# A change to a kernel

A Trainium2 kernel in raw Bass for eight cores. Each change is traced through the code before it is run; then its result is given, and at the end why.

## The inputs

From the reference program:

~~~python
D_MODEL = 1024
BATCH = 8
SEQ = 8192
DEPTH = 2
DEC_BATCH = 32
DEC_SEQ = 64
PAST_LEN = 4096
CHUNK = 64
MLP_CHUNK = 128
HEAD_DIM = 64
D_A = 512
N_HEADS_A = D_A // HEAD_DIM
D_B = 256
POOL_WINDOWS = (2, 4, 8, 16)
N_POOL_GROUPS = len(POOL_WINDOWS)
POOL_GROUP_DIM = D_B // N_POOL_GROUPS
POOL_STATE = max(POOL_WINDOWS) - 1
D_C = 256
N_HEADS_C = D_C // HEAD_DIM
CONV_W = 3
D_MIX = D_A + D_B + D_C
D_IN = 2 * D_A + D_B + 3 * D_C
D_FF = -(-8 * D_MODEL // (3 * 256)) * 256
ALPHA = (2 * DEPTH) ** 0.25
BETA = (8 * DEPTH) ** -0.25
LN_EPS = 1e-5
kernel_name = 'hybrid_stream_gmlp_pool_shortconv_step'
def setup_inputs(seed: int = 0) -> dict:
    key = jax.random.key(seed)
    ks = jax.random.split(key, 24)
    f32 = jnp.float32
    nrm = lambda k, shp, sc: jax.random.normal(k, shp, f32) * sc
    return {
        'x_prompt': nrm(ks[0], (BATCH, SEQ, D_MODEL), 1.0),
        'x_sample': nrm(ks[1], (DEC_BATCH, DEC_SEQ, D_MODEL), 1.0),
        'state_pool': nrm(ks[2], (DEPTH, DEC_BATCH, POOL_STATE, D_B), 1.0),
        'state_conv': nrm(ks[3], (DEPTH, DEC_BATCH, CONV_W - 1, D_C), 1.0),
        'ln_mix_g': 1.0 + nrm(ks[4], (DEPTH, D_MODEL), 0.02),
        'ln_mix_b': nrm(ks[5], (DEPTH, D_MODEL), 0.02),
        'w_in': nrm(ks[6], (DEPTH, D_MODEL, D_IN), D_MODEL ** -0.5),
        'v_norm_g': 1.0 + nrm(ks[7], (DEPTH, D_A), 0.02),
        'v_norm_b': nrm(ks[8], (DEPTH, D_A), 0.02),
        'w_spatial': nrm(ks[9], (DEPTH, N_HEADS_A, MLP_CHUNK, MLP_CHUNK), MLP_CHUNK ** -0.5),
        'b_spatial': 1.0 + nrm(ks[10], (DEPTH, N_HEADS_A, MLP_CHUNK), 0.02),
        'w_pool': nrm(ks[11], (DEPTH, N_POOL_GROUPS, POOL_GROUP_DIM, POOL_GROUP_DIM), POOL_GROUP_DIM ** -0.5),
        'pool_scale': 1.0 + nrm(ks[12], (DEPTH, D_B), 0.1),
        'conv_w': nrm(ks[13], (DEPTH, CONV_W, D_C), CONV_W ** -0.5),
        'w_out': nrm(ks[14], (DEPTH, D_MIX, D_MODEL), BETA * D_MIX ** -0.5),
        'ln_ffn_g': 1.0 + nrm(ks[15], (DEPTH, D_MODEL), 0.02),
        'ln_ffn_b': nrm(ks[16], (DEPTH, D_MODEL), 0.02),
        'w_gate': nrm(ks[17], (DEPTH, D_MODEL, D_FF), D_MODEL ** -0.5),
        'w_up': nrm(ks[18], (DEPTH, D_MODEL, D_FF), D_MODEL ** -0.5),
        'w_down': nrm(ks[19], (DEPTH, D_FF, D_MODEL), BETA * D_FF ** -0.5),
    }
~~~

## The kernel

This version passes the check below. Parts that the changes do not touch are left out, as marked.

~~~python
import bisect
import collections
import contextlib
import numpy as np
import concourse.bass as bass
import concourse.mybir as mybir
from concourse.bass_utils import run_bass_kernel_spmd
F32 = mybir.dt.float32
BF16 = mybir.dt.bfloat16
F16 = mybir.dt.float16
AF = mybir.ActivationFunctionType
ALU = mybir.AluOpType
D = 1024
DFF = 2816
NK = 8
NFC = 22
NFP = 11
ALPHA = float(4 ** 0.25)
EPS = 1e-5
NSLOT = 12
GFIRST = 4
NIN, NIO, NDNU = 16, 24, 42
# ... lines 23 to 28 left out
P_GM, P_BM, P_GF, P_BF, P_PS, P_CW, P_VG, P_VB = 0, 8, 16, 24, 32, 34, 40, 44
P_LAYER = 48
# ... lines 31 to 40 left out
class Sched:
# ... lines 42 to 48 left out
    def add(self, eng, fn, reads=(), writes=(), dma_chan=None):
        op = _Op(eng, fn, dma_chan is not None, dma_chan)
        op.idx = self.n
        self.n += 1
        deps = {}
        res = self.res
        def dep(o, raw):
            if (not o.is_dma) and (not op.is_dma) and o.eng == op.eng and op.eng == "pe":
                return
            deps[o.idx] = o
        for k in reads:
            st = res.get(k)
            if st is None:
                st = res[k] = [{}, {}]
            for o in st[0].values():
                dep(o, True)
        for k in writes:
            st = res.get(k)
            if st is None:
                st = res[k] = [{}, {}]
            for o in st[1].values():
                dep(o, False)
            for o in st[0].values():
                dep(o, False)
        tok = ("dma", dma_chan) if op.is_dma else eng
        for k in reads:
            res[k][1][tok] = op
        for k in writes:
            st = res[k]
            if st[1]:
                st[0] = {tok: op}
                st[1] = {}
            else:
                st[0][tok] = op
        op.deps = list(deps.values())
        if op.is_dma:
            c = self.chan_count.get(dma_chan, 0) + 1
            self.chan_count[dma_chan] = c
            op.sig = c
        self.ops[eng].append(op)
        return op
# ... lines 90 to 129 left out
    def emit(self, final_wait_eng="sp"):
# ... lines 131 to 144 left out
        with contextlib.ExitStack() as st:
            esem = {e: st.enter_context(nc.semaphore("s_" + e)) for e in self.ENGS}
# ... lines 147 to 174 left out
class Bg:
    def __init__(self):
        self.tasks = []
        self.credit = 0.0
        self.now = 0.0
    def add(self, task):
        self.tasks.append(task)
    def _step(self):
        task = self.tasks[0]
        kind, cost, fn = task.steps.pop(0)
        if kind != "p":
            fn()
        if not task.steps:
            self.tasks.pop(0)
    def advance(self, pe_us, dve_us, kinds="daA"):
        self.now += pe_us
        self.credit = max(min(self.credit + pe_us - dve_us, 2.0), -6.0)
        left = {k: 1 for k in kinds}
        while self.tasks:
            task = self.tasks[0]
            kind, cost, fn = task.steps[0]
            if kind == "p":
                if task.until is None:
                    task.until = self.now + cost
                if self.now < task.until:
                    return
                task.until = None
            elif kind != "x":
                if not left.get(kind):
                    return
                if kind == "d":
                    if self.credit <= 0:
                        return
                    self.credit -= cost
                left[kind] -= 1
            self._step()
    def finish(self, task):
        while task.steps:
            self._step()
class Task:
    def __init__(self, steps):
        self.steps = steps
        self.until = None
def build(npt):
    W = widths(npt)
# ... lines 220 to 222 left out
    def din(name, shape):
        return nc.dram_tensor(name, shape, F32, kind="ExternalInput").ap()
    def dout(name, shape):
        return nc.dram_tensor(name, shape, F32, kind="ExternalOutput").ap()
# ... lines 227 to 231 left out
    wiof = din("wiof", [2, NIO, 128, 1024])
    wsf = din("wsf", [2, 33, 2, 128, 1024])
    wst = din("wst", [2, 128, 8, 128])
    bsp = din("bsp", [2, 2, 4, 128])
    wpl = din("wpl", [2, 64, 4, 64])
    cst = din("cst", [128, 34])
    yp = dout("yp", [nt, 128, NK, 512])
    o_pool_p = dout("o_pool_p", [2, 128, 2, 15])
    o_pool_s = dout("o_pool_s", [2, 128, 2, 60])
    o_conv_p = dout("o_conv_p", [2, 128, 2, 2])
    o_conv_s = dout("o_conv_s", [2, 128, 2, 8])
    o_v = dout("o_v", [2, 256, 512])
    wio = nc.dram_tensor("wio", [2, NIO, 128, 1024], BF16).ap()
    wgu = nc.dram_tensor("wgu", [2, NFP, 7, 128, 1024], F16).ap()
    wdn = nc.dram_tensor("wdn", [2, 7, 6, 128, 2, 512], F16).ap()
    rs = nc.dram_tensor("rs", [2, 2, 128, NK, 512], F32).ap()
    mid = nc.dram_tensor("mid", [nt, 128, NK, 512], F32).ap()
# ... lines 249 to 252 left out
    yb = [sb("yA", [128, NK, 512], F32), sb("yB", [128, NK, 512], F32)]
# ... lines 254 to 256 left out
    stg = sb("stg", [128, 8, 512], F16)
    s5 = sb("s5", [128, 2, 512], F32)
    s11 = sb("s11", [128, 2, 512], F32)
    s12 = sb("s12", [128, 2, 512], F32)
# ... lines 261 to 266 left out
    wsP = sb("wsP", [128, 16, 128], BF16)
    bmP = sb("bmP", [128, 8, 128], F32)
    wpbd = sb("wpbd", [128, 4, 128], BF16)
    ones = sb("ones", [128, 128], BF16)
    cst_sb = sb("cst_sb", [128, 34], F32)
    pv = sb("pv", [128, 2 * P_LAYER], F32)
    av = sb("av", [128, 2 * P_LAYER], F32)
    a0 = sb("a0", [128, 2], F32)
    epst = sb("epst", [128, 1], F32)
    ptail = sb("ptail", [128, 2, 2, 15], F32)
    ctail = sb("ctail", [128, 2, 2, 2], F32)
    vst = sb("vst", [128, 4, 6], F32)
    vmv = sb("vmv", [128, 4, 2], F32)
    vrs = sb("vrs", [128, 4], F32)
# ... lines 281 to 287 stand in the diff
    def alloc(seed=0):
        assert banks
        for _ in range(len(banks)):
            b = banks.popleft()
            if width[b] >= seed:
                return b
            banks.append(b)
        b = banks.popleft()
        S.add("pe", lambda e: e.matmul(ps[:, b, :], lhsT=ones[:], rhs=wsP[:, 0:4, :].rearrange("p a b -> p (a b)"), start=True, stop=True),
              reads=["ones", ("wsP", 0)], writes=[PS(b)])
        wrote(b, 512)
        return b
    def release(b):
        assert b not in banks
        banks.append(b)
    def wrote(b, n):
        width[b] = n
    def PS(b):
        return ("ps", b)
    def hkeys(off, nbytes):
        return [("H", g) for g in range(off // 512, (off + nbytes - 1) // 512 + 1)]
    def hview(off, n, dt):
        size = 4 if dt == F32 else 2
        a = hid[:, off // 2:(off + n * size) // 2]
        return a if dt == F16 else a.bitcast(dt)
    class R:
# ... lines 314 to 319 left out
        def k(self, i):
            return hkeys(self.off + i * self.step, self.step)
        def all(self):
            return hkeys(self.off, self.nbytes)
# ... lines 324 to 326 left out
    def scratch(T, mixed=False):
# ... lines 328 to 336 left out
        c.parts = []
        for c0, n, nseg in ((0, 128, 1), (128, 256, 4)) if mixed else ((0, T, 1),):
# ... lines 339 to 360 left out
    def make_item(p, l):
        it = Item()
        it.p, it.l, it.seq, it.N = p, l, p + l * np_, W[p]
        it.par, N = it.seq % 2, W[p]
        it.tiles = []
# ... lines 366 to 374 left out
        it.x = lambda h, a, b: xtb[it.par][h][:, a:b, 0:N]
        it.XK = lambda h, a, b: [("xt", it.par, h, k) for k in range(a, b)]
        it.t = lambda w, a, b: tx[:, 4 * w + a:4 * w + b, 0:N]
        it.TK = lambda w, a, b: [("T", 4 * w + k) for k in range(a, b)]
        h5 = hid[:].rearrange("p (k s c) -> p k s c", k=NFP, s=5)
        it.h = lambda s, a, b: h5[:, a:b, s, 0:N]
        it.HK = lambda s, a, b: sum([hkeys(k * 5120 + s * 1024, 1024) for k in range(a, b)], [])
        it.yh = lambda h, d: yb[h][:, d, 0:N]
        it.YH = lambda h, d: [("y", h, d)]
# ... lines 384 to 389 left out
    for o in order:
        stg_, who, l = o[:3]
        if stg_ == "in":
            seq += [("io", l, u) for u in range(NIN)]
        elif stg_ == "out":
            seq += [("io", l, u) for u in range(NIN, NIO)]
        elif stg_ == "gu" and item(who, l).seq < PLAIN_GU:
            seq += [("pg", l, fp, q) for fp in range(o[3], o[4]) for q in range(4)]
        elif stg_ == "gu":
            seq += [("gu", l, fp, p) for fp in range(o[3], o[4]) for p in GU_ORDER]
        elif stg_ == "dn" and item(who, l).seq < PLAIN_DN:
            seq += [("pd", l, mh, kh, v) for mh in range(2) for kh, v in plain_order()]
        elif stg_ == "dn":
            seq += [("dn", l, u) for u in range(NDNU)]
# ... lines 404 to 416 stand in the diff
    def emit_load(n):
        kind, l = seq[n][:2]
# ... lines 419 to 434 stand in the diff
                at(n - 6, cast)
            return
        if kind == "io":
            u = seq[n][2]
            dst, src, keys = ring[:, s_, :], wio[l, u], [("wio", l, u)]
        elif kind == "gu":
            fp, p = seq[n][2:]
            dst, src, keys = ring[:, s_, :].bitcast(F16), wgu[l, fp, p], [("wg", l, fp, p)]
        elif kind == "pg":
# ... lines 444 to 446 left out
            S.add("pool", lambda e: e.dma_start(out=ring[:, s_, :].bitcast(F16).rearrange("p (c q) -> p c q", c=2), in_=src),
                  writes=[("ring", s_)], dma_chan=("wp", s_))
            return
        elif kind == "pd":
# ... lines 451 to 454 left out
            S.add("pool", lambda e: e.dma_start(out=ring[:, s_, 0:nc_ * 512].bitcast(F16).rearrange("p (c q) -> p c q", c=nc_), in_=src),
                  writes=[("ring", s_)], dma_chan=("wp", s_))
            return
        else:
# ... lines 459 to 463 left out
            keys = [("wd", l, p, c) for c in range(2 * v, 2 * v + nc_)]
        assert all(k in S.res for k in keys), seq[n]
        S.add("sp", lambda e: e.dma_start(out=dst, in_=src), reads=keys, writes=[("ring", s_)], dma_chan=("w", s_))
    plan = []
    def at(n, fn):
        st["at"] += 1
        bisect.insort(plan, (n, st["at"], fn))
# ... lines 471 to 478 left out
    def unit(kind, i=0):
        n = st["n"] + i
        assert n < st["ld"] and seq[n][0] == kind, (n, seq[n], kind)
        r = ring[:, n % NSLOT, :]
        return (r if kind == "io" else r.bitcast(F16)), ("ring", n % NSLOT)
    def pdma(fn, reads=(), writes=(), eng="sp"):
        st["pr"] += 1
        return S.add(eng, fn, reads=list(reads), writes=list(writes), dma_chan=("pr", st["pr"]))
    def bdma(fn, writes):
        S.add("act", fn, writes=writes, dma_chan="bsp")
    yev = {0: [], 1: []}
    for o in order:
        if o[0] == "out":
            yev[o[3]].append(("io", o[1], o[2]))
        elif o[0] == "dn":
            for h in range(2):
                yev[h].append(("dn", o[1], o[2]))
    def y_load(h, ev, d0, d1):
        kind, p, l = ev
        N, par = W[p], item(p, l).par
        if kind == "io":
            src, rd = (mid[2 * p + h], [("mid", 2 * p + h, d) for d in range(d0, d1)]) if l else (xp[2 * p + h], [])
        else:
            src, rd = rs[par, h], [("rs", par, h, d) for d in range(d0, d1)]
        S.add("sp", lambda e: e.dma_start(out=yb[h][:, d0:d1, 0:N], in_=src[:, d0:d1, 0:N]), reads=rd,
# ... lines 504 to 513 stand in the diff
        return yev[h][i + 1] if i + 1 < len(yev[h]) else None
    def load_xt(tl, l, seen=()):
        src = mid if l else xp
        for k in range(0, NK, 2):
            S.add("pool", lambda e, k=k: e.dma_start(out=tl.xt[:, k:k + 2, :].bitcast(BF16), in_=src[tl.t][:, k:k + 2, 0:tl.T]),
                  reads=[("mid", t, d) for t in ([tl.t] if l else []) + list(seen) for d in range(NK)], writes=tl.XT(k) + tl.XT(k + 1), dma_chan=("xt", tl.par, tl.h, k))
    wsTmp = tx[:, 0:4, :].rearrange("p a b -> p (a b)").bitcast(BF16).rearrange("p (h c) -> p h c", h=16)
    bmTmp = tx[:, 4:8, :].rearrange("p a b -> p (a b)").bitcast(F32).rearrange("p (h c) -> p h c", h=8)
    WST = [[("T", 0), ("T", 1)], [("T", 2), ("T", 3)]]
    BMT = [[("T", 4), ("T", 5)], [("T", 6), ("T", 7)]]
# ... lines 524 to 534 stand in the diff
    S.add("dve", lambda e: e.memset(a0[:, 1:2], 0.0), writes=["a0"])
    S.add("dve", lambda e: e.memset(ptail[:], 0.0), writes=["ptail0", "ptail1"])
    S.add("dve", lambda e: e.memset(ctail[:], 0.0), writes=["ctail0", "ctail1"])
    def first_x(tl, eng):
        for k in range(NK):
            S.add(eng, lambda e, k=k: e.tensor_copy(out=tl.xt[:, k, :].bitcast(BF16), in_=yb[tl.h][:, k, :]),
                  reads=[("y", tl.h, k)], writes=tl.XT(k))
    first_x(PI[0][0].tiles[0], "dve")
# ... lines 543 to 576 stand in the diff
            at(20 + 16 * h, lambda h=h: load_xt(PI[0][1].tiles[h], 0))
    def back(l, c, eng, p0, p1, src, keys, buf=0):
        if c < 22:
            fp, half = c // 2, c % 2
            dst = wgu[l, fp, p0:p1, :, half * 512:(half + 1) * 512].rearrange("c p q -> p c q")
# ... lines 582 to 586 left out
        S.add(eng, lambda e: e.dma_start(out=dst, in_=src), reads=sum(keys, []), writes=wk, dma_chan=("pw", eng, buf, p0))
    def prep(l, c, buf):
        A22, A21, A11, A12, Q2, Q3, Q1, Q4 = range(8)
        ap, K = ((stg, "stg"), (tx, "T"))[buf]
# ... lines 591 to 593 left out
        def add(o, x, y, op):
            S.add("pool", lambda e: e.tensor_tensor(out=ap[:, o, :], in0=ap[:, x, :], in1=ap[:, y, :], op=op),
                  reads=[(K, x), (K, y)], writes=[(K, o)])
        def wb(i, p0, p1):
            back(l, c, "pool", p0, p1, ap[:, i:i + p1 - p0, :], [[(K, q)] for q in range(i, i + p1 - p0)], buf)
# ... lines 599 to 623 left out
    steps = [f for c in range(33) for f in prep(1, c, 0)]
    for i, f in enumerate(steps):
        at(n0 + (n1 - n0) * i // len(steps), f)
    def fold_v_bias(l, var):
        BM = [("bm", l_, v, hh, i) for l_ in range(2) for v in range(2) for hh in range(2) for i in range(2)]
        w, wk = (wsTmp, WST[l] + [("wsTd", l_, g) for l_ in range(2) for g in range(2)]) if var else (wsP[:], [("wsP", l)])
        bm = bmTmp if var else bmP[:]
        for q in range(2):
# ... lines 632 to 636 left out
            for hq in range(4):
                h = 4 * q + hq
                j, hh = h // 2, h % 2
                pr = slice(hh * 64, (hh + 1) * 64)
# ... lines 641 to 649 left out
    def fold_pool(l, d):
        n = st["n"] + d
        s_ = n % NSLOT
# ... lines 653 to 668 left out
    lnt = {0: None, 1: None}
    def stats(tl, which, l, d, first, e2):
        T, s = tl.T, tl.slot
        _, ab, key = residual(which, l)
        y = tl.y(d)
        o2, k2 = (S2[:, s, 0:T], ("S2", s)) if first else (sq[:, d % 2, 0:T], ("sq", d % 2))
        S.add("act", lambda e: e.activation(out=o2, in_=y, func=AF.Square, bias=ab(d)), reads=tl.Y(d) + [key], writes=[k2])
        if first:
            S.add("dve", lambda e: e.tensor_scalar(out=S1[:, s, 0:T], in0=y, scalar1=ab(d), scalar2=None, op0=ALU.add),
                  reads=tl.Y(d) + [key], writes=[("S1", s)])
        else:
            S.add("dve", lambda e: e.scalar_tensor_tensor(out=S1[:, s, 0:T], in0=y, scalar=ab(d), in1=S1[:, s, 0:T], op0=ALU.add, op1=ALU.add),
                  reads=tl.Y(d) + [key, ("S1", s)], writes=[("S1", s)])
            S.add(e2, lambda e: e.tensor_tensor(out=S2[:, s, 0:T], in0=S2[:, s, 0:T], in1=o2, op=ALU.add), reads=[("S2", s), k2], writes=[("S2", s)])
    def ln_task(tl, which, l):
        T, s = tl.T, tl.slot
        _, ab, key = residual(which, l)
        g0 = l * P_LAYER + (P_GM if which == "mix" else P_GF)
        final = which == "ffn"
        bk = {}
        def high():
# ... lines 690 to 693 left out
        def total():
# ... lines 695 to 700 left out
        def mean():
            S.add("act", lambda e: e.activation(out=mu[:, 0:T], in_=ps[:, bk[0], 0:T], func=AF.Copy, scale=1.0 / D), reads=[PS(bk[0])], writes=["mu"])
            S.add("act", lambda e: e.activation(out=rsd[:, 0:T], in_=ps[:, bk[0], 0:T], func=AF.Square, scale=1.0 / D), reads=[PS(bk[0])], writes=["rsd"])
        def var():
            S.add("dve", lambda e: e.scalar_tensor_tensor(out=rsd[:, 0:T], in0=ps[:, bk[1], 0:T], scalar=1.0 / D, in1=rsd[:, 0:T],
                                                          op0=ALU.mult, op1=ALU.subtract), reads=[PS(bk[1]), "rsd"], writes=["rsd"])
# ... lines 707 to 711 left out
        def norm(d):
            y = tl.y(d)
            g = pv[:, g0 + d:g0 + d + 1]
            b_ = pv[:, g0 + 8 + d:g0 + 8 + d + 1]
            def f():
                S.add("dve", lambda e: e.scalar_tensor_tensor(out=y, in0=y, scalar=ab(d), in1=mu[:, 0:T], op0=ALU.add, op1=ALU.subtract),
                      reads=tl.Y(d) + [key, "mu"], writes=tl.Y(d))
                S.add("pool", lambda e: e.tensor_tensor(out=y, in0=y, in1=rsd[:, 0:T], op=ALU.mult), reads=tl.Y(d) + ["rsd"], writes=tl.Y(d))
            def h():
                if final:
                    S.add("act", lambda e: e.activation(out=y, in_=y, func=AF.Identity, scale=g, bias=b_), reads=tl.Y(d) + ["pv"], writes=tl.Y(d))
                else:
                    S.add("act", lambda e: e.activation(out=tl.xt[:, d, 0:T], in_=y, func=AF.Identity, scale=g, bias=b_),
                          reads=tl.Y(d) + ["pv"], writes=tl.XT(d))
# ... lines 726 to 732 stand in the diff
            fs = [norm(d)[i] for d in (2 * k, 2 * k + 1)]
            return lambda: [f() for f in fs]
        put_ = [("d", 1.5 * T / 512, two(k, 0)) for k in range(4)]
        act = [("a", 1.6, two(k, 1)) for k in range(4)]
        nop = ("x", 0.0, lambda: None)
        out, back = [nop] * 4, [nop] * 4
# ... lines 739 to 745 stand in the diff
                out[k] = ("x", 0.0, lambda d=d: y_keep(tl, d - 2, d + 2))
# ... lines 747 to 758 stand in the diff
            S.add("dve", lambda e: e.tensor_tensor(out=out, in0=a, in1=b, op=ALU.subtract), reads=ak + bk, writes=ok)
        for k in range(0, 4, 2):
            def f(k=k):
                op(it.t(0, k, k + 2), it.TK(0, k, k + 2), it.x(1, k, k + 2), it.XK(1, k, k + 2), it.x(0, k, k + 2), it.XK(0, k, k + 2))
                op(it.t(1, k, k + 2), it.TK(1, k, k + 2), it.x(1, 4 + k, 6 + k), it.XK(1, 4 + k, 6 + k), it.t(0, k, k + 2), it.TK(0, k, k + 2))
# ... lines 764 to 766 left out
            steps += [("d", 1.4 * it.N / 512, f), ("d", 1.4 * it.N / 512, g)]
        return Task(steps)
    def stage_in(tl, l):
        T, nch, mixed = tl.T, tl.T // 128, tl.mixed
        c_ = SCM if mixed else SCP[T]
        AE = eng2(tl.it, l, 2)
        pc = l * P_LAYER
        xt = (lambda k, a, b: tl.xt[:, k, a:b].bitcast(BF16))
        first_tile = tl.t == 0 and l == 0
        def own(q):
            if q.sample:
                return c_.ws.ap, c_.ws.all(), c_.bm.ap, c_.bm.all()
            return wsP[:, 8 * l:8 * l + 8, :], [("wsP", l)], bmP[:, 4 * l:4 * l + 4, :], [("bmat", l, 0)]
# ... lines 780 to 783 left out
        def seg(q, ap2d):
            return ap2d.rearrange("p (s q) -> p s q", s=q.nseg)
        def of(q, ap2d):
            return seg(q, ap2d[:, q.c0:q.c0 + q.n])
        def xb(q, j, a, n):
            return seg(q, q.xbuf.ap[:, j, 0:LP(q)])[:, :, a:a + n]
        def zb(q, j, a, n):
            return seg(q, q.zbuf.ap[:, j, 0:LC(q)])[:, :, a:a + n]
# ... lines 792 to 830 left out
        for c in range(nch):
# ... lines 832 to 834 left out
            if mixed and c:
# ... lines 836 to 838 left out
                S.add("dve", lambda e, z=z: e.tensor_tensor(out=z, in0=z, in1=c_.vrow.ap[:, 0, :], op=ALU.mult),
# ... lines 840 to 842 left out
                S.add("sp", lambda e, c=c, z=z: e.dma_start(out=o_v[l, (c - 1) * 128:c * 128, :], in_=z), reads=zk, dma_chan=("ov", c))
            release(b)
        for q in c_.parts:
            if q.sample:
                for j in range(2):
                    S.add("act", lambda e, q=q, j=j: e.copy(out=xb(q, j, 0, 15), in_=seg(q, c_.st1.ap[:, j, 0:60])), reads=c_.st1.all(), writes=q.xbuf.k(j))
                    S.add("act", lambda e, q=q, j=j: e.copy(out=zb(q, j, 0, 2), in_=seg(q, c_.st2.ap[:, j, 0:8])), reads=c_.st2.all(), writes=q.zbuf.k(j))
            else:
                S.add("act", lambda e, q=q: e.copy(out=q.xbuf.ap[:, :, 0:15], in_=ptail[:, l, :, :]), reads=["ptail%d" % l], writes=q.xbuf.all())
                S.add("act", lambda e, q=q: e.copy(out=q.zbuf.ap[:, :, 0:2], in_=ctail[:, l, :, :]), reads=["ctail%d" % l], writes=q.zbuf.all())
        def fm_group():
            w, wk = unit("io")
            b = alloc()
            for kc in range(NK):
                S.add("pe", lambda e, kc=kc, b=b, w=w: e.matmul(ps[:, b, 0:T], lhsT=w[:, kc * 128:(kc + 1) * 128],
                                                                rhs=xt(kc, 0, T), start=(kc == 0), stop=(kc == 7)),
                      reads=tl.XT(kc) + [wk], writes=[PS(b)])
            wrote(b, T)
# ... lines 861 to 887 stand in the diff
            return q.xbuf.ap[:, j, :], q.pscr.ap[:, 0, :], q.pscr.ap[:, 1, :], q.xbuf.k(j), q.pscr.k(0), q.pscr.k(1)
        def pool_sums(j):
            for q in c_.parts:
                X, A, B, XK, AK, BK = pool_views(q, j)
                n = LP(q)
                S.add(AE, lambda e, X=X, A=A, n=n: e.tensor_tensor(out=A[:, 1:n], in0=X[:, 1:n], in1=X[:, 0:n - 1], op=ALU.add), reads=XK, writes=AK)
                if j == 1:
                    S.add(AE, lambda e, A=A, B=B, n=n: e.tensor_tensor(out=B[:, 3:n], in0=A[:, 3:n], in1=A[:, 1:n - 2], op=ALU.add), reads=AK, writes=BK)
                    S.add(AE, lambda e, A=A, B=B, n=n: e.tensor_tensor(out=A[:, 7:n], in0=B[:, 7:n], in1=B[:, 3:n - 4], op=ALU.add), reads=BK, writes=AK)
        def pool_diff(j):
            for q in c_.parts:
# ... lines 899 to 902 left out
                S.add("dve", lambda e, A=A, B=B, n=n, o=o, w=w: e.scalar_tensor_tensor(out=B[:, o:n], in0=A[:, o - w:n - w], scalar=msk[:, j:j + 1], in1=A[:, o:n],
                                                                                       op0=ALU.mult, op1=ALU.add), reads=AK + ["cst"], writes=BK)
                df = c_.cat.ap[:, 4 + j, :]
                S.add("dve", lambda e, q=q, B=B, n=n, df=df: e.scalar_tensor_tensor(
                    out=of(q, df), in0=seg(q, B[:, 0:n])[:, :, 15:], scalar=rw[:, j:j + 1], in1=xb(q, j, 15, q.seglen),
                    op0=ALU.mult, op1=ALU.subtract), reads=BK + XK + ["cst"], writes=c_.cat.k(4 + j))
# ... lines 909 to 915 left out
        def gate_c(j):
            b = fm_group()
            for q in c_.parts:
                S.add("dve", lambda e, q=q: e.tensor_tensor(out=zb(q, j, 2, q.seglen), in0=zb(q, j, 2, q.seglen), in1=of(q, ps[:, b, :]), op=ALU.mult),
                      reads=[PS(b)] + q.zbuf.k(j), writes=q.zbuf.k(j))
            release(b)
            for q in c_.parts:
                S.add("act", lambda e, q=q: e.activation(out=of(q, c_.ybuf.ap[:, j, :]), in_=zb(q, j, 0, q.seglen), func=AF.Copy, scale=cw(0, j)),
                      reads=q.zbuf.k(j) + ["pv"], writes=c_.ybuf.k(j))
        def conv(j):
            for q in c_.parts:
                yv = of(q, c_.ybuf.ap[:, j, :])
                for k in (1, 2):
                    S.add("dve", lambda e, q=q, k=k, yv=yv: e.scalar_tensor_tensor(out=yv, in0=zb(q, j, k, q.seglen), scalar=cw(k, j), in1=yv, op0=ALU.mult, op1=ALU.add),
                          reads=q.zbuf.k(j) + c_.ybuf.k(j) + ["pv"], writes=c_.ybuf.k(j))
# ... lines 931 to 935 left out
        def spatial(j):
            bz = alloc()
            for q in c_.parts:
                ws, WS, _, _ = own(q)
                for c in range(q.c0 // 128, (q.c0 + q.n) // 128):
                    for hh in range(2):
                        h = 2 * j + hh
                        S.add("pe", lambda e, c=c, hh=hh, h=h, ws=ws: e.matmul(
                            ps[hh * 64:(hh + 1) * 64, bz, c * 128:(c + 1) * 128], lhsT=c_.vn.ap[:, c, h * 64:(h + 1) * 64], rhs=ws[:, h, :],
                            start=(c == 0), stop=(c == nch - 1), skip_group_check=True), reads=c_.vn.k(c) + WS, writes=[PS(bz)])
            wrote(bz, T)
            bu = fm_group()
            zs, zk = c_.zscr.ap[:, j % 2, 0:T], c_.zscr.k(j % 2)
            for q in c_.parts:
                _, _, bm, BM = own(q)
                n = q.n // 128
                cut = lambda a, q=q, n=n: a[:, q.c0:q.c0 + q.n].rearrange("p (c i) -> p c i", c=n)
                S.add("dve", lambda e, cut=cut, bm=bm, n=n: e.scalar_tensor_tensor(
                    out=cut(zs), in0=cut(ps[:, bz, :]), scalar=pv[:, pc + P_VG + j:pc + P_VG + j + 1],
                    in1=bm[:, j:j + 1, :].broadcast_to([128, n, 128]), op0=ALU.mult, op1=ALU.add), reads=[PS(bz), "pv"] + BM, writes=zk)
            release(bz)
            S.add("dve", lambda e: e.tensor_tensor(out=c_.cat.ap[:, j, 0:T], in0=zs, in1=ps[:, bu, 0:T], op=ALU.mult),
                  reads=[PS(bu)] + zk, writes=c_.cat.k(j))
            release(bu)
# ... lines 960 to 1009 stand in the diff
        return "pool" if l or it.p >= first else "dve"
    def first_acc(y, yk, b, n, ag, key):
        S.add("dve", lambda e: e.scalar_tensor_tensor(out=y, in0=y, scalar=ag, in1=ps[:, b, 0:n], op0=ALU.mult, op1=ALU.add),
              reads=[PS(b), key] + yk, writes=yk)
    def next_acc(y, yk, b, n):
        S.add("dve", lambda e: e.tensor_tensor(out=y, in0=y, in1=ps[:, b, 0:n], op=ALU.add), reads=[PS(b)] + yk, writes=yk)
    def stage_out(tl, l):
        T = tl.T
        c_ = SCM if tl.mixed else SCP[T]
        before_acc(tl.slot)
        ag, _, key = residual("mix", l)
        KO = (0, 4, 1, 6, 2, 5, 7, 3)
        e2 = "pool"
# ... lines 1023 to 1026 left out
        def mm(w, wk, b, i):
            k = KO[i]
            S.add("pe", lambda e: e.matmul(ps[:, b, 0:T], lhsT=w[:, k * 128:(k + 1) * 128], rhs=c_.cat.ap[:, k, 0:T], start=(i == 0), stop=(i == 7)),
                  reads=c_.cat.k(k) + [wk], writes=[PS(b)])
        for d in range(NK):
            if d < 2:
                if d == 0:
                    two_ = [unit("io", i) + (alloc(),) for i in range(2)]
# ... lines 1035 to 1039 left out
            else:
                w, wk = unit("io")
                b = alloc()
                if first and d + 1 < NK:
                    fold_pool(l, 1)
                for i in range(8):
                    mm(w, wk, b, i)
            wrote(b, T)
            done()
            if first and d == 1:
# ... lines 1050 to 1056 stand in the diff
        N = it.N
        eh = eng2(it, l)
        sc = N / 512
        plain = it.seq < PLAIN_GU
        if fp0 == 0:
            for tl in it.tiles:
                bg.finish(tl.task)
            if not plain:
                bg.finish(it.ttask)
        def plain_pair(fp):
            s_ = ((s11, "s11"), (s12, "s12"))
            for h in range(2):
                z, zk = s_[h]
                for part in range(2):
                    B = [alloc(), alloc()]
                    for kh in range(2):
                        w, wk = unit("pg", 0 if h else 2 * part + kh)
                        for i in range(2):
                            for k in range(4):
                                o = (k // 2) * 512 + (k % 2) * 256 + i * 128
                                S.add("pe", lambda e, w=w, b=B[i], k=k, o=o, kh=kh, h=h: e.matmul(
                                    ps[:, b, 0:N], lhsT=w[:, o:o + 128], rhs=it.x(h, 4 * kh + k, 4 * kh + k + 1)[:, 0, :],
# ... lines 1079 to 1160 left out
    def hsub(it, o, x, y, a, b, eng="dve"):
# ... lines 1162 to 1166 left out
    def stage_dn_plain(it, l):
        N = it.N
        for tl in it.tiles:
# ... lines 1170 to 1202 left out
        for tl in it.tiles:
            after_acc(tl, "ffn", l)
    def stage_dn(it, l, nxt):
        N = it.N
        sc = N / 512
        e2 = "pool"
        for tl in it.tiles:
# ... lines 1210 to 1220 left out
        for p, src in ((P1, 0), (P2, 2), (P6, 0), (P7, 1), (P4, 2), (P5, 4), (P3, 3)):
# ... lines 1222 to 1227 left out
            for m in range(4):
# ... lines 1229 to 1274 left out
                if e2 == "dve" and p in (P2, P4, P5, P3):
                    dve += 0.7
                yield 2.38 * sc, dve * sc, "" if p == P3 and m > 1 else "daA"
# ... lines 1278 to 1280 left out
    for o in order:
        stg_, p, l = o[:3]
        it = item(p, l)
        if stg_ == "in":
            g = stage_in(it.tiles[o[3]], l)
        elif stg_ == "out":
            g = stage_out(it.tiles[o[3]], l)
        elif stg_ == "gu":
            g = stage_gu(it, l, *o[3:])
        else:
            nxt = item(*o[3]) if o[3] is not None else None
# ... lines 1292 to 1297 stand in the diff
        S.emit(final_wait_eng="sp")
    return nc
def plain_order():
    out = []
# ... lines 1302 to 1309 left out
def stage_order(np_):
# ... lines 1311 to 1313 left out
    def io(x):
# ... lines 1315 to 1352 left out
    return cst
def _pack_io(w_in, w_out):
    out = np.empty((2, NIO, 128, 1024), np.float32)
    for l in range(2):
# ... lines 1357 to 1366 stand in the diff
        out[l, NIN:NIO] = wo.transpose(2, 1, 0, 3).reshape(8, 128, 1024)
    return out
def _pack_products(w_gate, w_up, w_down):
    out = np.empty((2, 33, 2, 128, 2, 512), np.float32)
    for l in range(2):
        for c in range(22):
            fp, half = c // 2, c % 2
            def blk(w, k0):
                v = w[l].reshape(8, 128, NFP, 2, 128)[k0 + 2 * half:k0 + 2 * half + 2, :, fp]
# ... lines 1376 to 1386 left out
def make_in_maps(inputs, n_cores, npt):
# ... lines 1388 to 1393 left out
        for at, a in ((P_GM, f["ln_mix_g"][l]), (P_BM, f["ln_mix_b"][l]), (P_GF, f["ln_ffn_g"][l]), (P_BF, f["ln_ffn_b"][l]),
                      (P_PS, f["pool_scale"][l]), (P_CW, f["conv_w"][l].reshape(-1)), (P_VG, f["v_norm_g"][l]), (P_VB, f["v_norm_b"][l])):
# ... lines 1396 to 1402 left out
    xp, xs, sp, sc = f["x_prompt"], f["x_sample"], f["state_pool"], f["state_conv"]
    maps = []
    W = widths(npt)
# ... lines 1406 to 1422 left out
def gather(results, n_cores, npt):
    W = widths(npt)
# ... lines 1425 to 1438 left out
~~~

## The check

Each version is built for the chip and then run in the instruction-level simulator with its race detector on. The run must end, and the outputs must be finite and agree with the reference within bounds. A version can fail by a data race, a semaphore race, a deadlock, NaN or inf, wrong values, a read of memory that it has not written, or a refusal by the build. The simulator fills memory that was never written with NaN and refuses most reads of bytes that still belong to an earlier tile. The race detector takes semaphore waits and drains, with what follows from them, as order. Queue order serves between TensorE's matmuls and transposes, except in the row-tile case below; on another engine it does not order a compute instruction's write after an earlier compute instruction's read, whatever the distance. It also counts as data races, when nothing orders them, two engines on one PSUM bank and 32-partition quadrant, reads included; two matmuls from different row tiles of one tiling mode into one bank and quadrant; and two Pool instructions in which different Q7 cores both read or both write the same 16 partitions, the cores being counted from each operand's start partition. A wait on an engine's compute instruction covers its earlier compute instructions. Most reads of SBUF or PSUM bytes last written under another tensor's name are refused, padding included.

## Change 1, to the kernel above

~~~diff
--- before.py
+++ after.py
@@ -281,7 +281,7 @@
     vnm = sb("vnm", [128, 4], F32)
     ps = nc.alloc_psum_tensor("ps", [128, 8, 512], F32)
     S = Sched(nc)
-    bg = Bg()
+    bg, bg2 = Bg(), Bg()
     st = {"n": 0, "ld": 0, "pr": 0, "at": 0}
     banks = collections.deque(range(8))
     width = [0] * 8
@@ -404,13 +404,16 @@
     when = [0.0]
     for x in seq:
         when.append(when[-1] + {"io": 1.85, "pg": 3.46, "pd": 3.46}.get(x[0], 1.73))
-    STG32 = [(hview(4096 * i, 1024, F32), hkeys(4096 * i, 4096)) for i in range(4)]
+    STG32 = [(hview(4096 * i, 1024, F32), hkeys(4096 * i, 4096)) for i in range(5)]
     STG32.append((tx[:, 8:12, :].rearrange("p a b -> p (a b)").bitcast(F32), [("T", i) for i in range(8, 12)]))
+    STG32 += [(b[:].rearrange("p a b -> p (a b)"), [(k, 0), (k, 1)]) for b, k in ((s5, "s5"), (s11, "s11"), (s12, "s12"))]
+    STG32 += [(stg[:, 4 * i:4 * i + 4, :].rearrange("p a b -> p (a b)").bitcast(F32), [("stg", 4 * i + q) for q in range(4)]) for i in range(2)]
+    NST = len(STG32)
     def emit_stage32(n):
         if n >= NIO:
             return
-        ap, keys = STG32[n % 5]
-        S.add("sp", lambda e: e.dma_start(out=ap, in_=wiof[0, n]), writes=keys, dma_chan=("s32", n % 5))
+        ap, keys = STG32[n % NST]
+        S.add("sp", lambda e: e.dma_start(out=ap, in_=wiof[0, n]), writes=keys, dma_chan=("s32", n % NST))
     def write_io(l, u, s_):
         S.add("sp", lambda e: e.dma_start(out=wio[l, u], in_=ring[:, s_, :]), reads=[("ring", s_)], writes=[("wio", l, u)],
               dma_chan=("w0", u % 6))
@@ -419,16 +422,16 @@
         s_ = n % NSLOT
         if n < NIO:
             assert seq[n] == ("io", 0, n)
-            ap, keys = STG32[n % 5]
+            ap, keys = STG32[n % NST]
             eng = ("act", "dve", "act", "dve", "pool", "pool", "dve", "pool", "pool", "dve", "pool", "pool")[n] if n < NSLOT else "pool" if n % 3 else "act"
             def cast():
                 if eng == "act":
                     S.add("act", lambda e: e.copy(out=ring[:, s_, :], in_=ap), reads=keys, writes=[("ring", s_)])
                 else:
                     S.add(eng, lambda e: e.tensor_copy(out=ring[:, s_, :], in_=ap), reads=keys, writes=[("ring", s_)])
-                emit_stage32(n + 5)
+                emit_stage32(n + NST)
                 if n < NIN:
-                    write_io(0, n, s_)
+                    at(n + 3, lambda: write_io(0, n, s_))
             if n < NSLOT:
                 cast()
             else:
@@ -504,10 +507,10 @@
               writes=[("y", h, d) for d in range(d0, d1)], dma_chan=("yl", h, d0))
     def y_save(tl, d0, d1):
         par, h = tl.par, tl.h
-        S.add("sp", lambda e: e.dma_start(out=rs[par, h, :, d0:d1, 0:tl.T], in_=yb[h][:, d0:d1, 0:tl.T]),
+        S.add("pool", lambda e: e.dma_start(out=rs[par, h, :, d0:d1, 0:tl.T], in_=yb[h][:, d0:d1, 0:tl.T]),
               reads=[("y", h, d) for d in range(d0, d1)], writes=[("rs", par, h, d) for d in range(d0, d1)], dma_chan=("ysv", par, h, d0))
     def y_keep(tl, d0, d1):
-        S.add("sp", lambda e: e.dma_start(out=mid[tl.t, :, d0:d1, 0:tl.T], in_=yb[tl.h][:, d0:d1, 0:tl.T]),
+        S.add("act", lambda e: e.dma_start(out=mid[tl.t, :, d0:d1, 0:tl.T], in_=yb[tl.h][:, d0:d1, 0:tl.T]),
               reads=[("y", tl.h, d) for d in range(d0, d1)], writes=[("mid", tl.t, d) for d in range(d0, d1)], dma_chan=("yk", tl.it.p % 4, tl.h, d0))
     def y_next(h, ev):
         i = yev[h].index(ev)
@@ -524,11 +527,15 @@
     for n in range(4):
         y_load(0, ("io", 0, 0), 2 * n, 2 * n + 2)
         emit_stage32(n)
-    emit_stage32(4)
+    for n in range(4, NST):
+        emit_stage32(n)
+    S.add("pool", lambda e: e.dma_start(out=wsP[:, 0:8, :], in_=wst[0]), writes=[("wsP", 0)], dma_chan=("ws", 0, 0))
+    S.add("dve", lambda e: e.memset(wpbd[:], 0.0), writes=["wpbd"])
+    for gg in range(2):
+        S.add("pool", lambda e, gg=gg: e.dma_start(out=wpbd[gg * 64:(gg + 1) * 64, :, gg * 64:(gg + 1) * 64], in_=wpl[gg]),
+              reads=["wpbd"], writes=[("wpbdd", gg)], dma_chan=("wp", gg))
     pdma(lambda e: e.dma_start(out=pv[:], in_=pvec), writes=["pv"], eng="act")
     pdma(lambda e: e.dma_start(out=cst_sb[:], in_=cst), writes=["cst"], eng="act")
-    S.add("dve", lambda e: e.memset(wsTmp, 0.0), writes=WST[0] + WST[1])
-    S.add("dve", lambda e: e.memset(wpbd[:], 0.0), writes=["wpbd"])
     S.add("dve", lambda e: e.memset(ones[:], 1.0), writes=["ones"])
     S.add("dve", lambda e: e.memset(epst[:], EPS), writes=["eps"])
     S.add("dve", lambda e: e.memset(a0[:, 0:1], ALPHA), writes=["a0"])
@@ -543,34 +550,40 @@
     for n in range(NSLOT):
         emit_load(n)
     st["ld"] = NSLOT
-    for l in range(2):
-        S.add("pool", lambda e, l=l: e.dma_start(out=wsP[:, 8 * l:8 * l + 8, :], in_=wst[l]), writes=[("wsP", l)], dma_chan=("ws", l, 0))
-    for gg in range(2):
-        S.add("pool", lambda e, gg=gg: e.dma_start(out=wpbd[gg * 64:(gg + 1) * 64, :, gg * 64:(gg + 1) * 64], in_=wpl[gg]),
-              reads=["wpbd"], writes=[("wpbdd", gg)], dma_chan=("wp", gg))
-    for l in range(2):
-        for i in range(2):
-            S.add("dve", lambda e, l=l, i=i: e.tensor_scalar(out=wpbd[:, 2 * l + i, :], in0=wpbd[:, 2 * l + i, :],
-                                                             scalar1=pv[:, l * P_LAYER + P_PS + i:l * P_LAYER + P_PS + i + 1], scalar2=None, op0=ALU.mult),
-                  reads=["pv", "wpbd", ("wpbdd", 0), ("wpbdd", 1)], writes=[("wpsc", l)])
-    for l in range(2):
-        for gg in range(2):
-            S.add("pool", lambda e, l=l, gg=gg: e.dma_start(
-                out=wsTmp[gg * 64:(gg + 1) * 64, 8 * l:8 * l + 8, gg * 64:(gg + 1) * 64], in_=wst[l, 0:64, :, 0:64]),
-                reads=WST[l], writes=[("wsTd", l, gg)], dma_chan="wsT")
-    for l in range(2):
+    def early():
+        for l in range(2):
+            for i in range(2):
+                S.add("dve", lambda e, l=l, i=i: e.tensor_scalar(out=wpbd[:, 2 * l + i, :], in0=wpbd[:, 2 * l + i, :],
+                                                                 scalar1=pv[:, l * P_LAYER + P_PS + i:l * P_LAYER + P_PS + i + 1], scalar2=None, op0=ALU.mult),
+                      reads=["pv", "wpbd", ("wpbdd", 0), ("wpbdd", 1)], writes=[("wpsc", l)])
+        S.add("dve", lambda e: e.tensor_scalar(out=av[:], in0=pv[:], scalar1=ALPHA, scalar2=None, op0=ALU.mult), reads=["pv"], writes=["av"])
+    def bias_rows(l):
         for hh in range(2):
             pr = slice(hh * 64, (hh + 1) * 64)
-            bdma(lambda e, l=l, hh=hh, pr=pr: e.dma_start(
+            bdma(lambda e, hh=hh, pr=pr: e.dma_start(
                 out=bmP[pr, 4 * l:4 * l + 4, :], in_=bsp[l, hh].unsqueeze(0).broadcast_to([64, 4, 128])), writes=[("bm", l, 0, hh, 0)])
-            for half in range(2):
-                bdma(lambda e, l=l, hh=hh, pr=pr, half=half: e.dma_start(
-                    out=bmTmp[pr, 4 * l:4 * l + 4, half * 64:(half + 1) * 64],
-                    in_=bsp[l, hh][:, 0:64].unsqueeze(0).broadcast_to([64, 4, 64])), writes=[("bm", l, 1, hh, half)])
-    S.add("dve", lambda e: e.tensor_scalar(out=av[:], in0=pv[:], scalar1=ALPHA, scalar2=None, op0=ALU.mult), reads=["pv"], writes=["av"])
-    for l in range(2):
-        S.add("dve", lambda e, l=l: e.memset(wsP[64:128, 8 * l:8 * l + 8, 0:64], 0.0), writes=[("wsP", l)])
-    at(6, lambda: y_load(1, ("io", 0, 0), 0, 8))
+    def late():
+        bias_rows(1)
+        S.add("pool", lambda e: e.dma_start(out=wsP[:, 8:16, :], in_=wst[1]), writes=[("wsP", 1)], dma_chan=("ws", 1, 0))
+        S.add("dve", lambda e: e.memset(wsP[64:128, 8:16, 0:64], 0.0), writes=[("wsP", 1)])
+        S.add("dve", lambda e: e.memset(wsTmp, 0.0), writes=WST[0] + WST[1])
+        for l in range(2):
+            for gg in range(2):
+                S.add("pool", lambda e, l=l, gg=gg: e.dma_start(
+                    out=wsTmp[gg * 64:(gg + 1) * 64, 8 * l:8 * l + 8, gg * 64:(gg + 1) * 64], in_=wst[l, 0:64, :, 0:64]),
+                    reads=WST[l], writes=[("wsTd", l, gg)], dma_chan="wsT")
+            for hh in range(2):
+                pr = slice(hh * 64, (hh + 1) * 64)
+                for half in range(2):
+                    bdma(lambda e, l=l, hh=hh, pr=pr, half=half: e.dma_start(
+                        out=bmTmp[pr, 4 * l:4 * l + 4, half * 64:(half + 1) * 64],
+                        in_=bsp[l, hh][:, 0:64].unsqueeze(0).broadcast_to([64, 4, 64])), writes=[("bm", l, 1, hh, half)])
+    bias_rows(0)
+    S.add("dve", lambda e: e.memset(wsP[64:128, 0:8, 0:64], 0.0), writes=[("wsP", 0)])
+    at(10, early)
+    at(NIO + 4, late)
+    for k in range(4):
+        at(12 + 2 * k, lambda k=k: y_load(1, ("io", 0, 0), 2 * k, 2 * k + 2))
     at(18, lambda: first_x(PI[0][0].tiles[1], "pool"))
     if np_ > 1:
         for h in range(2):
@@ -726,7 +739,7 @@
             return f, h
         def put(d0):
             def f():
-                S.add("sp", lambda e: e.dma_start(out=yp[tl.t, :, d0:d0 + 2, 0:T], in_=yb[tl.h][:, d0:d0 + 2, 0:T]),
+                S.add("act", lambda e: e.dma_start(out=yp[tl.t, :, d0:d0 + 2, 0:T], in_=yb[tl.h][:, d0:d0 + 2, 0:T]),
                       reads=tl.Y(d0) + tl.Y(d0 + 1), dma_chan=("y", tl.h, d0))
             return f
         def two(k, i):
@@ -739,7 +752,8 @@
         for k in range(4):
             d = 2 * k
             if not final:
-                out[k] = ("x", 0.0, lambda d=d: y_save(tl, d, d + 2))
+                if k % 2:
+                    out[k] = ("x", 0.0, lambda d=d: y_save(tl, d - 2, d + 2))
             elif l:
                 out[k] = ("x", 0.0, put(d))
             elif k % 2:
@@ -747,12 +761,14 @@
             nx = y_next(tl.h, ("dn" if final else "io", tl.it.p, l))
             if nx:
                 back[k] = ("x", 0.0, lambda d=d: y_load(tl.h, nx, d, d + 2))
-        steps = [("p", 2.0, None), ("a", 1.2, high), ("p", 4.5, None), ("x", 0.0, total), ("p", 1.2, None),
+        last = [] if final else [("a", 0.7, lambda: stats(tl, which, l, NK - 1, False, "pool"))]
+        steps = last + [("p", 2.0, None), ("a", 1.2, high), ("p", 4.5, None), ("x", 0.0, total), ("p", 1.2, None),
                  ("a", 1.2, mean), ("d", 0.7, var), ("A", 2.6, root),
                  put_[0], put_[1], act[0], out[0], put_[2], act[1], out[1], put_[3], act[2], out[2], act[3], out[3]]
-        for k in range(4):
-            steps += [("p", 4.0 if k == 0 else 2.5, None), back[k]]
-        return Task(steps)
+        task = Task(steps)
+        task.after = Task(sum([[("p", 4.0 if k == 0 else 2.5, None), back[k]] for k in range(4)], []))
+        steps.append(("x", 0.0, lambda: bg2.add(task.after)))
+        return task
     def t_task(it):
         steps = []
         def op(out, ok, a, ak, b, bk):
@@ -861,27 +877,36 @@
             done()
             return b
         dt = 1.73 * T / 512
-        for j in range(2):
+        def pool_in(j):
             b = fm_group()
             for q in c_.parts:
-                S.add("act", lambda e, q=q, j=j, b=b: e.copy(out=xb(q, j, 15, q.seglen), in_=of(q, ps[:, b, :])), reads=[PS(b)], writes=q.xbuf.k(j))
+                S.add("act", lambda e, q=q: e.copy(out=xb(q, j, 15, q.seglen), in_=of(q, ps[:, b, :])), reads=[PS(b)], writes=q.xbuf.k(j))
             release(b)
-            yield dt, 0.0
-        for q in c_.parts:
-            if q.sample:
-                for j in range(2):
-                    S.add("act", lambda e, q=q, j=j: e.copy(out=seg(q, c_.so1.ap[:, j, 0:60]), in_=xb(q, j, q.seglen, 15)), reads=q.xbuf.k(j), writes=c_.so1.k(j))
-                S.add("sp", lambda e: e.dma_start(out=o_pool_s[l], in_=c_.so1.ap[:, :, 0:60]), reads=c_.so1.all(), dma_chan="so1")
-            else:
-                S.add("act", lambda e, q=q: e.copy(out=ptail[:, l, :, :], in_=q.xbuf.ap[:, :, q.n:q.n + 15]), reads=q.xbuf.all(), writes=["ptail%d" % l])
-                if mixed:
-                    S.add("sp", lambda e: e.dma_start(out=o_pool_p[l], in_=ptail[:, l, :, :]), reads=["ptail%d" % l], dma_chan="so3")
-        for j in range(2):
+        def conv_in(j):
             b = fm_group()
             for q in c_.parts:
-                S.add("act", lambda e, q=q, j=j, b=b: e.copy(out=zb(q, j, 2, q.seglen), in_=of(q, ps[:, b, :])), reads=[PS(b)], writes=q.zbuf.k(j))
+                S.add("act", lambda e, q=q: e.copy(out=zb(q, j, 2, q.seglen), in_=of(q, ps[:, b, :])), reads=[PS(b)], writes=q.zbuf.k(j))
             release(b)
-            yield dt, 0.0
+        def pool_tail():
+            for q in c_.parts:
+                if q.sample:
+                    for j in range(2):
+                        S.add("act", lambda e, q=q, j=j: e.copy(out=seg(q, c_.so1.ap[:, j, 0:60]), in_=xb(q, j, q.seglen, 15)), reads=q.xbuf.k(j), writes=c_.so1.k(j))
+                    S.add("sp", lambda e: e.dma_start(out=o_pool_s[l], in_=c_.so1.ap[:, :, 0:60]), reads=c_.so1.all(), dma_chan="so1")
+                else:
+                    S.add("act", lambda e, q=q: e.copy(out=ptail[:, l, :, :], in_=q.xbuf.ap[:, :, q.n:q.n + 15]), reads=q.xbuf.all(), writes=["ptail%d" % l])
+                    if mixed:
+                        S.add("sp", lambda e: e.dma_start(out=o_pool_p[l], in_=ptail[:, l, :, :]), reads=["ptail%d" % l], dma_chan="so3")
+        def conv_tail():
+            for q in c_.parts:
+                if q.sample:
+                    for j in range(2):
+                        S.add("act", lambda e, q=q, j=j: e.copy(out=seg(q, c_.so2.ap[:, j, 0:8]), in_=zb(q, j, q.seglen, 2)), reads=q.zbuf.k(j), writes=c_.so2.k(j))
+                    S.add("sp", lambda e: e.dma_start(out=o_conv_s[l], in_=c_.so2.ap[:, :, 0:8]), reads=c_.so2.all(), dma_chan="so2")
+                else:
+                    S.add("act", lambda e, q=q: e.copy(out=ctail[:, l, :, :], in_=q.zbuf.ap[:, :, q.n:q.n + 2]), reads=q.zbuf.all(), writes=["ctail%d" % l])
+                    if mixed:
+                        S.add("sp", lambda e: e.dma_start(out=o_conv_p[l], in_=ctail[:, l, :, :]), reads=["ctail%d" % l], dma_chan="so4")
         rw = cst_sb[:, 0:2]
         msk = cst_sb[:, 2:4]
         def pool_views(q, j):
@@ -960,50 +985,51 @@
         zt = 2.1 * T / 512
         dv = T / 512 * (1.3 if mixed else 1.0)
         ps_ = 0.0 if AE == "pool" else 0.75 * dv
-        pool_sums(0)
+        conv_in(0)
+        yield dt, 0.0
+        gate_c(0)
+        conv(0)
+        yield dt, 2.2 * dv
+        conv_in(1)
+        yield dt, 0.0
+        gate_c(1)
+        conv(1)
+        conv_tail()
+        yield dt, 2.2 * dv
         if first_tile:
             fold_v_bias(0, 0)
-        gate_c(0)
-        yield dt, 0.7 + ps_
         spatial(0)
-        conv(0)
+        yield zt, 1.45 * dv
+        pool_in(0)
+        pool_sums(0)
+        yield dt, ps_
+        spatial(1)
         pool_diff(0)
+        yield zt, 3.0 * dv
+        pool_in(1)
+        pool_tail()
         pool_sums(1)
-        yield zt, 4.6 * dv + 3 * ps_
-        gate_c(1)
-        for q in c_.parts:
-            if q.sample:
-                for j in range(2):
-                    S.add("act", lambda e, q=q, j=j: e.copy(out=seg(q, c_.so2.ap[:, j, 0:8]), in_=zb(q, j, q.seglen, 2)), reads=q.zbuf.k(j), writes=c_.so2.k(j))
-                S.add("sp", lambda e: e.dma_start(out=o_conv_s[l], in_=c_.so2.ap[:, :, 0:8]), reads=c_.so2.all(), dma_chan="so2")
-            else:
-                S.add("act", lambda e, q=q: e.copy(out=ctail[:, l, :, :], in_=q.zbuf.ap[:, :, q.n:q.n + 2]), reads=q.zbuf.all(), writes=["ctail%d" % l])
-                if mixed:
-                    S.add("sp", lambda e: e.dma_start(out=o_conv_p[l], in_=ctail[:, l, :, :]), reads=["ctail%d" % l], dma_chan="so4")
-        yield dt, 0.7
-        spatial(1)
-        conv(1)
-        yield zt, 3.0 * dv
+        yield dt, 3 * ps_
+        spatial(2)
+        yield zt, 1.45 * dv
         gate_b(0)
-        yield dt, 0.7
-        spatial(2)
         pool_diff(1)
-        yield zt, 3.0 * dv
+        yield dt, 2.2 * dv
         gate_b(1)
         yield dt, 0.7
         spatial(3)
         yield zt, 1.45 * dv
-        if tl.t == 1 and l == 0:
+        if tl.t == 2 and l == 0:
             fold_v_bias(1, 0)
             fold_v_bias(0, 1)
             fold_v_bias(1, 1)
     def before_acc(s):
         if lnt[s] is not None:
             bg.finish(lnt[s])
+            bg2.finish(lnt[s].after)
     def after_acc(tl, which, l):
         s = tl.slot
-        if lnt[s] is not None:
-            bg.finish(lnt[s])
+        before_acc(s)
         tl.task = lnt[s] = ln_task(tl, which, l)
         bg.add(tl.task)
     def eng2(it, l, first=1):
@@ -1050,7 +1076,8 @@
                 fold_pool(l, 0)
             first_acc(tl.y(d), tl.Y(d), b, T, ag(d), key)
             release(b)
-            stats(tl, "mix", l, d, d == 0, e2)
+            if d + 1 < NK:
+                stats(tl, "mix", l, d, d == 0, e2)
             yield 1.73 * T / 512, 1.55 * T / 512, "" if d > 5 else "daA"
         after_acc(tl, "mix", l)
     def stage_gu(it, l, fp0, fp1):
@@ -1292,6 +1319,7 @@
             g = stage_dn_plain(it, l) if it.seq < PLAIN_DN else stage_dn(it, l, nxt)
         for place in g:
             bg.advance(*place)
+            bg2.advance(place[0], 0.0, "")
     while bg.tasks:
         bg.finish(bg.tasks[0])
     with nc.allow_non_contiguous_dma(reason="small parameter and state transfers"):
@@ -1357,10 +1385,7 @@
         wi = w_in[l].reshape(8, 128, 2048)
         for u in range(4):
             out[l, u] = wi[2 * u:2 * u + 2, :, 512:1024].transpose(1, 0, 2).reshape(128, 1024)
-        cols = [1024, 1152, 1792, 1920]
-        for c0 in (1536, 1280):
-            for j in range(2):
-                cols += [c0 + 128 * j, 256 * (c0 == 1280) + 128 * j]
+        cols = [1792, 1536, 1920, 1664, 0, 1024, 128, 1152, 256, 1280, 1408, 384]
         for i, c0 in enumerate(cols):
             out[l, 4 + i] = wi[:, :, c0:c0 + 128].transpose(1, 0, 2).reshape(128, 1024)
         wo = w_out[l].reshape(8, 128, 8, 128)
~~~

### Trace

1. Hunks in order.
 - A second queue `bg2`.
 - `STG32` grows from 5 to 11 staging areas (fifth `hid` block, s5, s11, s12, both halves of stg). The modulus becomes `NST`, and `write_io` moves from inside the cast to `at(n + 3, ...)`.
 - `y_save` moves to the pool queue; `y_keep` and `put` to the act queue.
 - Start-up loads are split into an immediate part, `early` at 10 and `late` at 28. `y_load(1)` is split into four at 12, 14, 16, 18.
 - `y_save` is issued once per two k, over four d.
 - The last mix `stats` goes into `ln_task`, and the y reloads go into `task.after` on `bg2`.
 - `stage_in` is reordered, with `fold_v_bias` for the other variants at `tl.t == 2`.
 - `before_acc` and `after_acc` are extended, the main loop advances `bg2`, and `cols` is reordered.

2. Does `cols` match the new unit order? After four v units the stage consumes conv_in(0) 1792, gate_c(0) 1536, conv_in(1) 1920, gate_c(1) 1664, spatial(0) 0, pool_in(0) 1024, spatial(1) 128, pool_in(1) 1152, spatial(2) 256, gate_b(0) 1280, gate_b(1) 1408, spatial(3) 384. The list is 1792, 1536, 1920, 1664, 0, 1024, 128, 1152, 256, 1280, 1408, 384. All twelve agree.

3. Does the reordered `stage_in` keep its data? `conv_tail` reads zbuf after both gates, as before; `conv` writes only ybuf. `pool_tail` reads xbuf after both `pool_in` calls, and the sums write only pscr. pscr is reused by `pool_sums(1)` after `pool_diff(0)`. This closes on the printed order.

4. Do the bias rows share the channel "bsp" dangerously? `bias_rows(0)` gives signals 1 and 2. `fold_v_bias(0, 0)` in tile 0 has the full `BM` list available as its read keys, though its consuming lines are left out. If it reads that list, the later `bdma` writes of those keys are added after it and take a dependency on it through the reader entry. The wait for 32 is then not met by later increments.

5. Constants. `wpbd` is zeroed, then loaded by DMAs that read "wpbd", then scaled in `early` at 10. `av` is also made there. The printed users of the scaled `wpbd` are in the out stage, unit 16 on. `late` at 28 fills the half for layer 1, whose items come after. The wsTmp area in tx now has to live until tile 2; the placement of the layer 0 `prep` calls is left out, so this stays open.

6. Background tasks. `Task(steps)` keeps the list, so the later `steps.append` is part of it. The task's last step adds `task.after` to `bg2`, so `bg2.finish(lnt[s].after)` following `bg.finish` always finds it queued or already done. The saves at k=1 and k=3 cover d 0..3 and 4..7 before the reloads begin. The last stats come before `high`. In the out stage this holds; the dn stages' opening lines are left out. Moving DMAs to act or pool keeps the key dependencies, since `dep` skips only PE pairs.

7. Staging areas. Casts 0..11 are immediate; casts 12..23 run at 6..17. Refills are n=11..23 into areas 11%11=0 up to 23%11=1. s5, s11, s12 are next used in gu, well after unit 24. Block 5 of `hid` is bytes 16384..20479; the scratch offsets are left out.

8. Does the delayed `write_io` still read its own unit? The cast writes `ring[:, s_, :]` with s_ = n % 12, and the save reads the same slot at st["n"] = n + 3. First trips: unit 0 is cast in slot 0 and saved at 3. Load 12 also takes slot 0, but its cast is at 12 - 6 = 6. Since 3 is before 6, units 0..11 are safe: unit 11 is saved at 14 and cast 23 runs at 17.

9. Middle trip: unit 12 is cast in slot 0 at 6, and its save is planned at 15. The slot's next load is 24, also slot 0. `if n < NIO` is false for 24, so it has no deferred cast: `emit_load` adds the SP DMA at once, with `writes=[("ring", s_)]`. Twelve loads are made up front (`st["ld"] = NSLOT`), and one load per consumed unit puts load 24 at the completion of unit 12, st["n"] = 13. The function that does this is among the left-out lines 471 to 478. A lead that fills the twelve slots gives 13, two units before 15. The rest of the plan fits it: load 12 arrives at 1, before its cast at 6.

10. What does the scheduler do with this order? Load 24 reads `("wio", 0, 0)`, written by the save of unit 0 at 3, so its assertion holds. It waits for unit 12's matmuls and overwrites slot 0 with unit 0's weights. The save added at 15 reads key `("ring", 0)`, whose last writer is now load 24. It waits for that load and stores unit 0's block in `wio[0, 12]`. Everything is ordered, so there is no race, and the bytes are written and finite.

11. The last trips are the same. Unit 13: load 25 at 14, save at 16. Unit 14: load 26 at 15, save at 17. Unit 15, slot 3: load 27 at 16, save at 18. So `wio[0, 12..15]` receive v-column blocks 0..3 instead of columns 256, 1280, 1408 and 384. Before the change the save stood directly after the cast and was added before any later load.

12. Who reads these rows? Tile 1's `stage_in` takes units 24..39. Load 36 reads `wio[0, 12]`, is issued around 25, and finds the key present. spatial(2), gate_b(0), gate_b(1) and spatial(3) then multiply by the wrong weights for every layer 0 tile after tile 0. Outputs stay finite and differ widely, since whole projections are replaced.

13. Weighing. The reordered columns, the split queues and the bias channel close, or rest on left-out lines. The delayed save goes wrong in program order on every schedule if loads keep the ring's full lead. The only doubt is the unprinted load trigger, plus the life of wsTmp, which would also show as values. The forecast is finite but wrong outputs.

Verdict before the run: it gives wrong values (chance of passing: 27 in 100).

### Result

The version failed with a semaphore race.

~~~text
SemaphoreRace: SP (I-41655) increments semaphore 153:c48 from 16 to 32 and is not ordered after Pool (I-37942)'s wait for it >= 16, which can be met by SP (I-41648) (incremented it to 16) and also by this update: on hardware the wait may pass after either.
~~~

## Trying a fix

Pool waits for 16 on a channel whose second SP increment is unordered. Saves 1 and 7 share ("w0", 1) and are planned at 4 and 10. Cast 13, on Pool, runs at 7 and writes slot 1, so it waits for save 1. Save 7 needs only cast 7, an earlier Pool instruction. Save 6 is held back by load 23, which waits for cast 12 on act. That load and five saves lie between saves 1 and 7, fitting I-41648 and I-41655. Before the change, saves 0 to 11 preceded cast 12, likely letting a wait count both. `at(n + 3, ...)` set this off; it also saves units 12 to 15 after their slots are reloaded (steps 9 to 11). Saves 0 to 11 must precede position 6, later ones follow their casts; no semaphore is added.

~~~diff
--- before.py
+++ after.py
@@ -431,6 +431,8 @@
                     S.add(eng, lambda e: e.tensor_copy(out=ring[:, s_, :], in_=ap), reads=keys, writes=[("ring", s_)])
                 emit_stage32(n + NST)
-                if n < NIN:
-                    at(n + 3, lambda: write_io(0, n, s_))
+                if n < NSLOT:
+                    at(3 + n // 4, lambda: write_io(0, n, s_))
+                elif n < NIN:
+                    write_io(0, n, s_)
             if n < NSLOT:
                 cast()
~~~

Saves 0 to 11 are added at 3, 4 and 5, still after the start-up loads, so every cast from 6 on sees the same channel counts as in the passing version. Saves 12 to 15 follow their casts at 6 to 9, before loads 24 to 27, which also gives wio its right rows. The semaphore count is unchanged. What remains is the life of wsTmp until tile 2 and the bias channel, both resting on left-out lines. Chance of passing: 70 in 100.

The patched version failed with a semaphore race.

~~~text
SemaphoreRace: Activation (I-26569) waits for semaphore $152 c47 >= 16, which can be met by SP (I-41649) (incremented it to 16) and also by SP (I-41655) (incremented it to 32): on hardware the wait may pass after either.
~~~

### A second try, on top of the first

The first try named the right channel fault, but its patch fell short: cast 12's wait does not count both saves. Saves 0 to 11 now stand in a row, so I-41649 and I-41655, six apart, fit saves 0 and 6 on ("w0", 0). Cast 12 on act, at 6, writes slot 0 and waits for save 0 at 16. Save 6 waits only for cast 6 on dve, whose input was loaded before any save, so nothing puts it after cast 12 or after save 0's increments. Adding it earlier in the program changes only which wait races. The modulus 6 in `write_io` is smaller than the ring's twelve slots. With modulus 12, save 12 is the next on channel 0; it waits for cast 12, which waited for save 0. Units 13 to 15 follow the same chain.

~~~diff
--- before.py
+++ after.py
@@ -417,5 +417,5 @@
     def write_io(l, u, s_):
         S.add("sp", lambda e: e.dma_start(out=wio[l, u], in_=ring[:, s_, :]), reads=[("ring", s_)], writes=[("wio", l, u)],
-              dma_chan=("w0", u % 6))
+              dma_chan=("w0", u % NSLOT))
     def emit_load(n):
         kind, l = seq[n][:2]
~~~

Each of the first twelve saves has its own channel, and a second save on one comes only after the cast that waited for the first, so neither increment can meet the other's wait. Other callers of `write_io` only get finer channels. Six semaphores are added; $152 for c47 leaves about 100 above it, and the channels still to come look like fewer. The life of wsTmp until tile 2 remains unproved and is the larger risk. Chance of passing: 62 in 100.

The patched version passed the check.

The run confirms the two hunks together; the patched version was not run on a chip. `u % NSLOT` cures the race. Saves 1 to 11 lose part of their delay through `3 + n // 4`, which no run shows to be needed, and 12 to 15 lose all of it. Equal channel counts, on which the first forecast rested, did not help: the casts still wait for their own slot's save alone. Its cause's "likely letting a wait count both" was a guess at left-out lines, and the second message still shows 16 with both saves ahead of the cast. Its "`at(n + 3, ...)` set this off" was too narrow, since the race stayed when the saves were moved ahead of the cast. The second forecast's semaphore budget and its other callers of `write_io` were guesses too.

## Why change 1 failed

For a wait for at least a count, an increment that it did not count but that could also meet it must be ordered after the wait or after the increments it counted; the race message states the case where neither holds.

Standing ahead of the cast did not alone protect the kernel before the change: the second run put both saves ahead of the cast again and still raced. What did protect it is likely the staging order. With five areas, cast u + 1 issued load u + 6 on SP behind save u, and save u + 6 waited for the cast of that load. The Trainium skill's page on DMA says that a semaphore increment lands only after every earlier write from its DMA engine. With eleven areas, loads 6 to 10 are issued up front and load 11 by cast 0, so all six precede every save, which broke that chain. The delayed saves also fall behind loads 12 to 22, which casts 1 to 11 issue at start-up.

The same page says that two transfers in flight on one semaphore can fill a count before the first has landed. Unless an unprinted wait separates the saves, cast 13 could overwrite slot 1 while save 1 reads it. Not run.

The trace in hindsight. Step 8 went wrong. It asked only whether the slot still held its data, found "units 0..11 are safe", and never wrote down the channel `("w0", u % 6)`. Step 4 had made this very check for "bsp". Step 1 had noted the growth from 5 to 11 areas, but no step asked which saves the old refills had stood behind. Step 10's "Everything is ordered, so there is no race" held for ring keys on units 12 to 15, not for the semaphore counts of saves 0 to 11. Step 13 was false for the same reason where it named the load trigger and the life of wsTmp as the only doubt.

The wrong-values fault of steps 9 to 12 is likely real but was not run separately; it rests on loads keeping the ring's full lead. The patched version does not have it, since `elif n < NIN` saves directly after the cast. The forecast ranked that fault first because the race was not seen.

To carry over. When transfers on a shared channel are moved, or other transfers are moved around them, list every transfer on that channel with its issue point and every wait on it. Each later increment must be ordered after the earlier wait or after the increments which that wait counted, even where the buffers are safe.
